# A change to a kernel

A Trainium2 kernel in raw Bass. Each change is traced through the code before it is run; then its result is given, and at the end why.

## The inputs

From the reference program:

~~~python
D_MODEL = 1024
BATCH = 1
SEQ = 256
DEPTH = 2
DEC_BATCH = 1
DEC_SEQ = 32
PAST_LEN = 512
CHUNK = 64
MIX_WIDTH = D_MODEL
C_CONV = MIX_WIDTH // 2
CONV_WIDTH = 31
N_HEADS = 8
HEAD_DIM = (MIX_WIDTH - C_CONV) // N_HEADS
ATT_WIDTH = N_HEADS * HEAD_DIM
N_IDX_HEADS = 8
IDX_DIM = 64
MAX_TOPK = 256
Q_BLOCK = 128
D_FF = 2816
ROPE_THETA = 10000.0
EPS = 1e-6
ATT_SCALE = HEAD_DIM ** -0.5
IDX_SCALE = IDX_DIM ** -0.5
IDX_HEAD_SCALE = N_IDX_HEADS ** -0.5
IN_COLS = 2 * C_CONV + 3 * ATT_WIDTH + N_IDX_HEADS * IDX_DIM + IDX_DIM + N_IDX_HEADS
kernel_name = 'hymba_conformer_dsa_stream_step'
_drawn_inputs = setup_inputs
def setup_inputs(seed: int = 0) -> dict:
    key = jax.random.key(seed)
    ks = jax.random.split(key, 24)
    f32 = jnp.float32
    def nrm(k, shape, scale):
        return jax.random.normal(k, shape, f32) * scale
    def gain(k, shape):
        return 1.0 + 0.02 * jax.random.normal(k, shape, f32)
    return {
        'x_prompt': nrm(ks[0], (BATCH, SEQ, D_MODEL), 1.0),
        'x_sample': nrm(ks[1], (DEC_BATCH, DEC_SEQ, D_MODEL), 1.0),
        'cache_k': nrm(ks[2], (DEPTH, DEC_BATCH, PAST_LEN, N_HEADS, HEAD_DIM), 1.0),
        'cache_v': nrm(ks[3], (DEPTH, DEC_BATCH, PAST_LEN, N_HEADS, HEAD_DIM), 1.0),
        'cache_kidx': nrm(ks[4], (DEPTH, DEC_BATCH, PAST_LEN, IDX_DIM), 1.0),
        'state_conv': nrm(ks[5], (DEPTH, DEC_BATCH, CONV_WIDTH - 1, C_CONV), 0.5),
        'ffn1_norm_pre': gain(ks[6], (DEPTH, D_MODEL)),
        'ffn1_norm_post': gain(ks[7], (DEPTH, D_MODEL)),
        'ffn1_w_up': nrm(ks[8], (DEPTH, D_MODEL, 2 * D_FF), D_MODEL ** -0.5),
        'ffn1_w_down': nrm(ks[9], (DEPTH, D_FF, D_MODEL), D_FF ** -0.5),
        'mix_norm_pre': gain(ks[10], (DEPTH, D_MODEL)),
        'mix_norm_post': gain(ks[11], (DEPTH, D_MODEL)),
        'w_in': nrm(ks[12], (DEPTH, D_MODEL, IN_COLS), D_MODEL ** -0.5),
        'conv_w': nrm(ks[13], (DEPTH, CONV_WIDTH, C_CONV), CONV_WIDTH ** -0.5),
        'conv_b': nrm(ks[14], (DEPTH, C_CONV), 0.02),
        'conv_ln_g': gain(ks[15], (DEPTH, C_CONV)),
        'conv_ln_b': nrm(ks[16], (DEPTH, C_CONV), 0.02),
        'w_out': nrm(ks[17], (DEPTH, MIX_WIDTH, D_MODEL), MIX_WIDTH ** -0.5),
        'ffn2_norm_pre': gain(ks[18], (DEPTH, D_MODEL)),
        'ffn2_norm_post': gain(ks[19], (DEPTH, D_MODEL)),
        'ffn2_w_up': nrm(ks[20], (DEPTH, D_MODEL, 2 * D_FF), D_MODEL ** -0.5),
        'ffn2_w_down': nrm(ks[21], (DEPTH, D_FF, D_MODEL), D_FF ** -0.5),
    }
def setup_inputs(seed=0):
    import zlib
    import numpy as np
    out = dict(_drawn_inputs(seed))
    spreads = {}
    factors = {'ffn2_norm_pre': 3.009, 'ffn2_norm_post': 3.907}
    for name, (base, spread) in spreads.items():
        noise = np.random.default_rng([zlib.crc32(name.encode()), seed]).standard_normal(out[name].shape)
        drawn = base * np.exp(spread * noise) if base else spread * noise
        out[name] = __import__('jax').numpy.asarray(drawn.astype(out[name].dtype))
    for name, factor in factors.items():
        out[name] = (out[name] * factor).astype(out[name].dtype)
    return out
~~~

## The kernel

This version passes the check below. Parts that the changes do not touch are left out, as marked.

~~~python
from contextlib import ExitStack
import numpy as np
import concourse.bass as bass
from concourse import mybir
F32 = mybir.dt.float32
F32R = mybir.dt.float32r
ALU = mybir.AluOpType
ACT = mybir.ActivationFunctionType
AX_X = mybir.AxisListType.X
P = 128
D = 1024
SEQ = 256
DEC = 32
T = SEQ + DEC
PAST = 512
SKEYS = PAST + DEC
DEPTH = 2
DFF = 2816
KD = D // P
KF = DFF // P
CC = 512
CT = CC // P
TAPS = 31
HIST = TAPS - 1
HEADS = 8
HD = 64
# ... lines 27 to 35 left out
TOK = [(0, 128), (128, 128), (256, 32)]
# ... lines 37 to 39 left out
WIDX = 2 * HD + HEADS
EXT = HIST + SEQ + HIST + DEC
CO = EXT - HIST
# ... lines 43 to 50 stand in the diff
    return (f // 2) * U_LAYER + (f % 2) * (U_UP + U_DOWN + U_IN + U_OUT)
def mix_unit(m):
    return m * U_LAYER + U_UP + U_DOWN
def gain(n, l, c):
    return (n * DEPTH + l) * KD + c
def cvec(n, l, ct):
    return 6 * DEPTH * KD + (n * DEPTH + l) * CT + ct
def build(nc, ins, consts, outs):
    (y_prompt, y_sample, prompt_k, prompt_v, prompt_ki, prompt_conv,
     sample_k, sample_v, sample_ki, sample_conv) = outs
    with ExitStack() as ctx:
# ... lines 62 to 64 left out
        at = [0]
        def sb(name, shape, dt=F32):
            size = int(np.prod(shape[1:])) * 4
            t = nc.alloc_sbuf_tensor_at(name, list(shape), dt, offset=BASE + at[0])
            at[0] += (size + 31) // 32 * 32
            assert at[0] <= SIZE - 64, (name, at[0])
            return t
        def sem(name):
            return ctx.enter_context(nc.semaphore(name))
# ... lines 74 to 77 left out
        hh = sb("hh", [P, KD, T], F32R)
        hl = sb("hl", [P, KD, T], F32R)
        y = sb("y", [P, KD * T])
        cinv = sb("cinv", [P, CO])
        accx = sb("accx", [P, T])
        sq = sb("sq", [P, 2, T])
        ysq = sb("ysq", [P, 2 * T])
        acc = sb("acc", [P, T])
        root = sb("root", [P, T])
# ... lines 87 to 92 stand in the diff
        ghi = sb("ghi", [P, KF * T], F32R)
        glo = sb("glo", [P, KF * T], F32R)
        g_end = at[0]
        proj_at = at[0]
        proj = sb("proj", [P, 24 * T])
        ident = sb("ident", [P, P])
        ones = sb("ones", [P, P])
# ... lines 100 to 102 left out
        par = sb("par", [P, 120])
        taps = sb("taps", [P, DEPTH * CT * TAPS])
        ext = sb("ext", [P, CT, EXT])
        kiT = sb("kiT", [P, T])
# ... lines 107 to 115 left out
        stat = sb("stat", [P, 10 * 8])
        statein = sb("statein", [HIST, CC])
# ... lines 118 to 129 stand in the diff
        ropb = sb("ropb", [P, T])
        kc_at = at[0]
# ... lines 132 to 134 left out
        kirow = sb("kirow", [P, 3, HD])
        assert at[0] <= g_end, at[0] - g_end
        at[0] = g_at
        kTs = sb("kTs", [P, 4, SKEYS])
# ... lines 139 to 146 stand in the diff
        yc = sb("yc", [P, CT, CO])
        crow = sb("crow", [HIST, 2, CC])
        assert at[0] <= proj_at + Q * T * 4
        at[0] = g_at
        xrow = sb("xrow", [P, 3, D])
        prow = sb("prow", [120, P])
        trow = sb("trow", [TAPS, DEPTH * CC])
        ps = ctx.enter_context(nc.psum_tensor("ps", [P, 8 * 512], F32))
        def bank(b, rows=slice(0, P), lo=0, n=T):
            return ps[rows, 512 * b + lo:512 * b + lo + n]
# ... lines 157 to 165 left out
        w_used = sem("w_used")
        x_ready = sem("x_ready")
# ... lines 168 to 172 left out
        hh_ready = sem("hh_ready")
        hl_ready = sem("hl_ready")
# ... lines 175 to 179 left out
        glo_ready = sem("glo_ready")
        ysq_ready = sem("ysq_ready")
        y_saved = sem("y_saved")
        acc_ready = sem("acc_ready")
        ss_done = sem("ss_done")
        proj_saved = sem("proj_saved")
        tail_in = sem("tail_in")
        tail_hi = sem("tail_hi")
        tail_lo = sem("tail_lo")
# ... lines 189 to 210 left out
        u_ready = sem("u_ready")
        st_T = sem("st_T")
        st_ready = sem("st_ready")
# ... lines 214 to 219 stand in the diff
        csq_used = sem("csq_used")
        croot_ready = sem("croot_ready")
# ... lines 222 to 227 left out
        krow_T = sem("krow_T")
# ... lines 229 to 235 left out
        pv_done = sem("pv_done")
# ... lines 237 to 242 left out
        act_chain = sem("act_chain")
# ... lines 244 to 249 left out
        def _(sp):
# ... lines 251 to 259 left out
            def down_step(f, i):
                w = w_of[f % 2][1]
                u = ffn_unit(f) + U_UP
                for r in range(6):
                    d, part = divmod(r, 3)
                    load(r % 2, u + 12 * i + 2 * r - 2,
                         strip_view(w, f // 2, part * 8 * P, PARTS[part] * P, (2 * i + d) * STRIP), PARTS[part])
            def in_step(m, i, c0):
                u = mix_unit(m)
                load(0, u + 4 * i - 2, strip_view("w_in", m, 0, D, c0))
                load(1, u + 4 * i, strip_view("w_in", m, 0, D, c0 + STRIP))
# ... lines 271 to 295 left out
        def _(act):
            n_chain = [0]
            def link(ins_):
                n_chain[0] += 1
                ins_.then_inc(act_chain, 1)
                act.wait_ge(act_chain, n_chain[0])
            def split_hi(unit, raw_slot, split_slot, half, raw_count, n=8, old=True):
                act.wait_ge(loaded[raw_slot], 16 * raw_count)
                if old:
                    act.wait_ge(w_used, unit - 3)
                act.activation(whi[:, split_slot, 0:n, :], raw[:, raw_slot, 0:n, half * P:(half + 1) * P],
                               ACT.Copy).then_inc(hi_ready, 1)
            def split_quad(u0, i, rel, down_raw=None, old=True):
                q, half = divmod(rel, 2)
                split_hi(u0 + 4 * i + rel, q, rel, half, u0 // 4 + i + 1, 8, old)
            def split_x(s, hq, g):
                for c in range(KD):
                    act.wait_ge(x_ready, 8 * s + c + 1)
                    act.activation(hh[:, c, :], x[:, c, :], ACT.Copy, scale=par[:, g + c:g + c + 1]).then_inc(hh_ready, 1)
# ... lines 315 to 317 left out
            def pre_root(s):
                act.wait_ge(sx_done, s + 1)
                act.activation(root[:], bank(6), ACT.Sqrt, bias=epsc[:, 0:1], scale=1.0 / D).then_inc(root_ready, 1)
            def post_root(s, half_step):
                k = 4.0 if half_step else 1.0
                act.wait_ge(ss_done, s + 1)
                act.activation(root[:], bank(6), ACT.Sqrt, bias=epsc[:, 1:2] if half_step else epsc[:, 0:1],
# ... lines 325 to 331 stand in the diff
                link(act.activation(stat[:, 79:80], epsc[:, 0:1], ACT.Sqrt))
# ... lines 333 to 349 stand in the diff
                sqrt_table()
                ud = u + U_UP
                def ahead(i, j, last):
                    jj = j + 4
                    if jj < 12:
                        r, half = divmod(jj, 2)
                        split_hi(ud + 12 * i + jj, r % 2, jj % 4, half, ud // 4 + 3 * i + r // 2 + 1, PARTS[r % 3])
                    elif not last:
                        r, half = divmod(jj - 12, 2)
                        split_hi(ud + 12 * i + jj, r % 2, jj % 4, half, ud // 4 + 3 * i + 3 + r // 2 + 1, 8)
# ... lines 360 to 368 stand in the diff
                else:
                    down_step(0, False)
                    down_step(1, True)
                post_root(s, True)
            def mixer(m, s):
                u = mix_unit(m)
                act.wait_ge(tail_in, 48 * (m + 1))
                act.activation(wthi[:], wtail[:], ACT.Copy).then_inc(tail_hi, 1)
                def in_step(i, first):
                    for j in range(4):
# ... lines 379 to 386 stand in the diff
                act.activation(wiT[:], bank(5, slice(0, HEADS)), ACT.Copy).then_inc(tail_saved, 1)
                act.wait_ge(kidx_T, m + 1)
                act.activation(kiTs[:, 0:PAST], bank(5, n=PAST), ACT.Copy).then_inc(kiTs_ready, 1)
                for hp in range(4):
                    act.wait_ge(kcT_done, 4 * m + hp + 1)
                    act.activation(kTs[:, hp, 0:PAST], bank(hp, n=PAST), ACT.Copy).then_inc(kTs_ready, 1)
                act.wait_ge(rope_done, 13 * m + 5)
                act.activation(kiTs[:, PAST:SKEYS], kiT[:, SEQ:T], ACT.Copy).then_inc(kiTs_ready, 1)
                for g in range(2):
                    act.wait_ge(lgS_done, 2 * m + g + 1)
                    act.activation(relS[:, g, :], bank(2 * g, n=SKEYS), ACT.Relu, scale=HD ** -0.5).then_inc(relS_ready, 1)
                for h in range(HEADS):
# ... lines 399 to 401 left out
                    act.activation(relP[:, h % 2, :], bank(6 + h % 2, n=384), ACT.Relu,
                                   scale=HD ** -0.5).then_inc(rel_ready, 1)
                with act.Fori(1, 4) as i:
                    in_step(i, False)
                act.wait_ge(st_T, m + 1)
                act.activation(ext[:, :, HIST + SEQ:HIST + SEQ + HIST],
# ... lines 408 to 415 stand in the diff
                                   scale=rtok[0:n, tt:tt + 1]).then_inc(vrow_ready, 1)
                for hp in range(4):
                    act.wait_ge(rope_done, 13 * m + 5 + 4 + hp + 1)
                    act.activation(kTs[:, hp, PAST:SKEYS], proj[:, (K + hp) * T + SEQ:(K + hp + 1) * T],
                                   ACT.Copy).then_inc(kTs_ready, 1)
                def softmax_exp(n):
                    act.wait_ge(max_ready, 10 * m + n + 1)
                    spans = [(0, SKEYS)] if n < 2 else [(0, P), (P, 384)]
                    for j, (a, b) in enumerate(spans):
                        last = act.activation(prob[:, n % 2, a:b], prob[:, n % 2, a:b], ACT.Exp,
                                              bias=stat[:, 8 * n + 2 + j:8 * n + 3 + j],
                                              accum_out=stat[:, 8 * n + 4 + j:8 * n + 5 + j])
                    last.then_inc(exp_ready, 1)
                def save_pT(n):
# ... lines 430 to 432 left out
                    if n < 2:
                        act.activation(probT[:, n % 2, 0:512], bank(4, n=512), ACT.Copy)
                        act.activation(probT[0:DEC, n % 2, 512:640], bank(5, slice(0, DEC), n=P),
                                       ACT.Copy).then_inc(pT_ready, 1)
                    else:
                        act.activation(probT[:, n % 2, 0:384], bank(4 + n % 2, n=384), ACT.Copy).then_inc(pT_ready, 1)
                def save_att(n):
                    if n == 1:
                        act.wait_ge(pv_done, 10 * m + 2)
                        act.activation(y[:, 4 * T:8 * T].rearrange("p (c t) -> p c t", c=4)[:, :, SEQ:T],
                                       bank(7, n=P).rearrange("p (c t) -> p c t", c=4), ACT.Copy).then_inc(att_saved, 1)
                    elif n % 2:
                        hp = (n - 2) // 2
# ... lines 446 to 456 stand in the diff
                        for ct in range(CT):
                            act.wait_ge(dev_ready, 4 * m + ct + 1)
                            if ct >= 2:
                                act.wait_ge(csq_used, 4 * m + ct - 1)
                            act.activation(y[:, (ct % 2) * CO:(ct % 2 + 1) * CO], yc[:, ct, :],
                                           ACT.Square).then_inc(csq_ready, 1)
                    if n == 8:
                        act.wait_ge(csq_used, 4 * m + 4)
                        act.activation(cinv[:], bank(3, n=CO), ACT.Sqrt, bias=epsc[:, 0:1],
                                       scale=1.0 / CC).then_inc(croot_ready, 1)
                save_att(9)
                for ct in range(CT):
                    act.wait_ge(cn_ready, 4 * m + ct + 1)
                    for src, dst, n in ((0, 0, SEQ), (SAMPLE_AT, SEQ, DEC)):
                        last = act.activation(y[:, ct * T + dst:ct * T + dst + n], yc[:, ct, src:src + n], ACT.Silu,
                                              bias=par[:, cvec(2, m, ct):cvec(2, m, ct) + 1],
                                              scale=par[:, cvec(1, m, ct):cvec(1, m, ct) + 1])
                    link(last)
                    act.activation(hh[:, ct, :], y[:, ct * T:(ct + 1) * T], ACT.Copy).then_inc(hh_ready, 1)
                sqrt_table()
                for g in range(2):
                    act.wait_ge(crow_T, 2 * m + g + 1)
                    act.activation(crow[:, g, :], bank(2 * g + 1, slice(0, HIST), n=CC), ACT.Copy).then_inc(crow_ready, 1)
                for tt, b in enumerate((0, 2, 1)):
                    n = TOK[tt][1]
                    act.wait_ge(krow_T, 4 * m + tt + 1)
                    act.activation(krow[0:n, tt, :], bank(b, slice(0, n), n=CC), ACT.Copy).then_inc(krow_ready, 1)
                act.wait_ge(krow_T, 4 * m + 4)
                for tt, (t0, n) in enumerate(TOK):
                    last = act.activation(kirow[0:n, tt, :], bank(3, slice(0, n), HD * tt, HD), ACT.Copy)
                last.then_inc(krow_ready, 1)
# ... lines 488 to 495 stand in the diff
            for name, dst in (("ident", ident), ("swap", swap), ("cosT", cosT), ("sinT", sinT), ("stack", stack)):
                act.dma_start(dst[:], consts[name]).then_inc(const_in, 16)
            for n, name in enumerate(("ffn1_norm_pre", "ffn1_norm_post", "mix_norm_pre", "mix_norm_post",
                                      "ffn2_norm_pre", "ffn2_norm_post")):
                r = gain(n, 0, 0)
                act.dma_start(prow[r:r + DEPTH * KD, :], ins[name].rearrange("l (c p) -> (l c) p", p=P)).then_inc(par_in, 16)
            for n, name in enumerate(("conv_b", "conv_ln_g", "conv_ln_b")):
                r = cvec(n, 0, 0)
                act.dma_start(prow[r:r + DEPTH * CT, :], ins[name].rearrange("l (c p) -> (l c) p", p=P)).then_inc(par_in, 16)
# ... lines 505 to 508 left out
            act.activation(taps[:], bank(5, n=DEPTH * CT * TAPS), ACT.Copy).then_inc(par_ready, 1)
# ... lines 510 to 520 left out
            for n in range(6):
                tt, half = divmod(n, 2)
                act.wait_ge(yT_done, n + 1)
                k = TOK[tt][1]
                act.activation(xrow[0:k, tt, half * 512:(half + 1) * 512], bank(n, slice(0, k), n=512),
                               ACT.Copy).then_inc(yrow_ready, 1)
        @block.vector
        def _(dve):
            n_chain = [0]
            def link(ins_):
                n_chain[0] += 1
                ins_.then_inc(dve_chain, 1)
                dve.wait_ge(dve_chain, n_chain[0])
            def split_lo(unit, raw_slot, split_slot, half, n=8):
                dve.wait_ge(hi_ready, unit + 1)
                cols = slice(half * P, (half + 1) * P)
                dve.tensor_tensor(wlo[:, split_slot, 0:n, :], raw[:, raw_slot, 0:n, cols],
                                  whi[:, split_slot, 0:n, :].bitcast(F32), ALU.subtract).then_inc(lo_ready, 1)
            def split_quad(u0, i, rel):
                q, half = divmod(rel, 2)
                split_lo(u0 + 4 * i + rel, q, rel, half)
            def low_x(hq, g, c):
                dve.wait_ge(hh_ready, 8 * hq + c + 1)
                dve.scalar_tensor_tensor(out=hl[:, c, :], in0=x[:, c, :], scalar=par[:, g + c:g + c + 1],
                                         in1=hh[:, c, :].bitcast(F32), op0=ALU.mult, op1=ALU.subtract).then_inc(hl_ready, 1)
            def rms_x(s):
                dve.wait_ge(root_ready, 2 * s + 1)
                dve.reciprocal(rinv[:], root[:]).then_inc(r_ready, 1)
                dve.wait_ge(r_ready, s + 1)
            def clear_acc(s):
# ... lines 551 to 557 stand in the diff
                link(dve.reciprocal(rinv[:], root[:]))
                dve.wait_ge(y_saved, 8 * s + 8)
                for c in range(KD):
                    k = slice((c % 2) * T, (c % 2 + 1) * T)
                    link(dve.scalar_tensor_tensor(out=upd[:, k], in0=y[:, c * T:(c + 1) * T],
                                                  scalar=par[:, g + c:g + c + 1], in1=rinv[:],
                                                  op0=ALU.mult, op1=ALU.mult))
                    dve.tensor_tensor(x[:, c, :], x[:, c, :], upd[:, k], ALU.add).then_inc(x_ready, 1)
                    if hq_next is not None and c >= 1:
                        low_x(hq_next, g_next, c - 1)
                if hq_next is not None:
# ... lines 569 to 581 stand in the diff
                                          ghi[:, bass.ds((2 * i + j) * T, T)].bitcast(F32),
                                          ALU.subtract).then_inc(glo_ready, 1)
                    for j in range(2):
                        dve.wait_ge(w_used, u + 4 * i + 2 + j + 1)
                        if not first:
                            dve.wait_ge(glo_ready, KF * f + 2 * i + j - 1)
                        dve.tensor_tensor(gt[:, j * T:(j + 1) * T], bank(b0[2 + j]), rinv[:],
                                          ALU.mult).then_inc(up_ready, 1)
                        dve.wait_ge(up_ready, KF * f + 2 * i + j + 1)
                        dve.wait_ge(silu_ready, KF * f + 2 * i + j + 1)
                        dve.tensor_tensor(gt[:, j * T:(j + 1) * T], gt[:, j * T:(j + 1) * T],
                                          sil[:, j * T:(j + 1) * T], ALU.mult).then_inc(gt_ready, 1)
                        split_quad(u + 4, i, 2 + j)
                        low(j)
                up_step(0, True)
                with dve.Fori(1, UP_STEPS) as i:
                    up_step(i, False)
                ud = u + U_UP
                clear_acc(s)
# ... lines 601 to 618 stand in the diff
                if k:
                    dve.wait_ge(rope_done, 13 * m + k)
                link(dve.tensor_tensor(ropa[:], tile, cosR[:], ALU.mult))
                link(dve.tensor_tensor(ropb[:], bank(b), sinR[:], ALU.mult))
                dve.tensor_tensor(tile, ropa[:], ropb[:], ALU.add).then_inc(rope_done, 1)
            def top_k(rows, a, b, k):
                for _ in range(k // 8):
# ... lines 626 to 631 stand in the diff
                for k in range(4):
                    rope(m, k, proj[:, (QI + k) * T:(QI + k + 1) * T], 6 + k % 2)
                rope(m, 4, kiT[:], 6)
                dve.wait_ge(wi_T, m + 1)
                dve.tensor_copy(rtok[:, 0:2], bank(4, lo=24, n=2))
                link(dve.tensor_copy(rtok[0:DEC, 2:3], bank(4, slice(0, DEC), 26, 1)))
                for tt, (t0, n) in enumerate(TOK):
                    last = dve.tensor_scalar(wrow[0:n, 8 * tt:8 * tt + 8], bank(4, slice(0, n), 8 * tt, 8),
# ... lines 640 to 662 left out
                dve.tensor_copy(score[0:DEC, 384:928], bank(4, slice(0, DEC), n=SKEYS)).then_inc(scoreS_saved, 1)
# ... lines 664 to 680 left out
                dve.tensor_tensor(ext[:, :, HIST:HIST + SEQ], pa[:, :, 0:SEQ], pg[:, :, 0:SEQ], ALU.mult)
                dve.tensor_tensor(ext[:, :, EXT - DEC:EXT], pa[:, :, SEQ:T], pg[:, :, SEQ:T],
                                  ALU.mult).then_inc(u_ready, 1)
# ... lines 684 to 703 stand in the diff
                    dve.wait_ge(s_done, 10 * m + n + 1)
                    if n >= 2:
# ... lines 706 to 708 left out
                    for j, (a, b) in enumerate(spans):
# ... lines 710 to 725 left out
                def low_mix(k, c):
                    dve.wait_ge(hh_ready, 8 * (4 * m + 2) + k + 1)
                    dve.tensor_tensor(hl[:, c, :], y[:, c * T:(c + 1) * T], hh[:, c, :].bitcast(F32),
                                      ALU.subtract).then_inc(hl_ready, 1)
                softmax_max(0)
                for n in range(10):
# ... lines 732 to 735 left out
                    if n == 6:
                        dve.wait_ge(mu_done, m + 1)
                        for ct in range(CT):
                            dve.scalar_tensor_tensor(out=yc[:, ct, :], in0=bank(1, n=CO), scalar=-1.0 / CC,
                                                     in1=yc[:, ct, :], op0=ALU.mult, op1=ALU.add).then_inc(dev_ready, 1)
# ... lines 741 to 744 left out
                for ct in range(CT):
                    dve.tensor_tensor(yc[:, ct, :], yc[:, ct, :], cinv[:], ALU.mult).then_inc(cn_ready, 1)
                low_mix(3, 7)
# ... lines 748 to 754 stand in the diff
            dve.memset(epsc[:, 0:1], EPS)
            dve.memset(epsc[:, 1:2], 4.0 * EPS)
            dve.memset(ext[:, :, 0:HIST], 0.0).then_inc(ms_ready, 1)
            dve.wait_ge(par_ready, 1)
            for c in range(KD):
                dve.wait_ge(x_T, c + 1)
                dve.tensor_copy(x[:, c, :], bank(c % 4)).then_inc(x_ready, 1)
# ... lines 762 to 766 left out
            for l in range(DEPTH):
                ffn(2 * l, 3 * l, gain(1, l, 0), 4 * l + 1, gain(2, l, 0))
                mixer(l, 3 * l + 1, gain(3, l, 0), 4 * l + 3, gain(4, l, 0))
                dve.wait_ge(lo_ready, ffn_unit(2 * l + 1) + 4)
                ffn(2 * l + 1, 3 * l + 2, gain(5, l, 0), *((4 * l + 4, gain(0, l + 1, 0)) if l < DEPTH - 1 else (None, None)))
        @block.gpsimd
        def _(pool):
            def split_lo(unit, raw_slot, split_slot, half):
                pool.wait_ge(hi_ready, unit + 1)
                cols = slice(half * P, (half + 1) * P)
                pool.tensor_tensor(wlo[:, split_slot, :, :], raw[:, raw_slot, :, cols],
                                   whi[:, split_slot, :, :].bitcast(F32), ALU.subtract).then_inc(lo_ready, 1)
# ... lines 779 to 781 left out
            def sum_x(s):
                pool.wait_ge(sq_ready, 8 * s + 1)
                pool.memset(accx[:], 0.0).then_inc(accx_ready, 2)
                for c in range(KD):
                    pool.wait_ge(sq_ready, 8 * s + c + 1)
                    pool.wait_ge(accx_ready, 10 * s + c + 2)
                    pool.tensor_tensor(accx[:], accx[:], sq[:, c % 2, :], ALU.add).then_inc(accx_ready, 1)
# ... lines 789 to 812 stand in the diff
                pool.dma_start(sample_conv[m, 0], crow[:, 1, :]).then_inc(rows_out, 16)
                for ready, need, buf, pr, sa in ((vrow_ready, 3 * m + 3, vrow, prompt_v, sample_v),
# ... lines 815 to 824 left out
            pool.wait_ge(rows_out, 16 * 8 * DEPTH)
        @block.tensor
        def _(pe):
            def triple(out, slot, k, hi, lo, start, stop):
                pe.matmul(out, wlo[:, slot, k, :], hi, start=start, stop=False)
                pe.matmul(out, whi[:, slot, k, :], lo, start=False, stop=False)
                return pe.matmul(out, whi[:, slot, k, :], hi, start=False, stop=stop)
# ... lines 832 to 845 stand in the diff
                    pe.wait_ge(lo_ready, u + 4 * i + rel + 1)
                    pe.wait_ge(gr_ready if rel < 2 else up_ready, KF * f + 2 * i + rel % 2 - 1)
                    for k in range(KD):
                        last = triple(bank(rel), rel, k, hh[:, k, :], hl[:, k, :], k == 0, k == KD - 1)
                    last.then_inc(w_used, 1)
            def down_step(f, s, i, first):
                ud = ffn_unit(f) + U_UP
                for d in range(2):
                    for part in range(3):
                        for col in range(2):
                            j = 6 * d + 2 * part + col
                            pe.wait_ge(lo_ready, ud + 12 * i + j + 1)
                            if part == 0:
                                if first:
                                    pe.wait_ge(gr_ready if d == 0 else up_ready, KF * f + KF)
                                else:
                                    pe.wait_ge(y_saved, 8 * s + 4 * i + 2 * d + col - 3)
                            if first and d == 0 and col == 0:
                                pe.wait_ge(glo_ready, KF * f + 8 * part + PARTS[part])
                            for k in range(PARTS[part]):
                                kk = 8 * part + k
                                last = triple(bank(2 * d + col), j % 4, k, ghi[:, kk * T:(kk + 1) * T],
# ... lines 868 to 885 stand in the diff
                        o = bank(b, slice(0, n))
                        pe.matmul(o, wtlo[:, k, c0:c0 + n], hh[:, k, :], start=(k == 0), stop=False)
                        pe.matmul(o, wthi[:, k, c0:c0 + n], hl[:, k, :], start=False, stop=False)
                        last = pe.matmul(o, wthi[:, k, c0:c0 + n], hh[:, k, :], start=False, stop=(k == KD - 1))
# ... lines 890 to 945 left out
                def in_step(i):
                    for rel in range(4):
                        pe.wait_ge(lo_ready, u + 4 * i + rel + 1)
                        pe.wait_ge(proj_saved, 24 * m + 4 * i + rel - 3)
                        for k in range(KD):
                            last = triple(bank(rel), rel, k, hh[:, k, :], hl[:, k, :], k == 0, k == KD - 1)
                        last.then_inc(w_used, 1)
# ... lines 953 to 974 left out
                for tt, (t0, n) in enumerate(TOK):
                    for c in range(4):
                        o = (V + c) * T + t0
# ... lines 978 to 984 stand in the diff
                def conv_var():
                    for ct in range(CT):
                        pe.wait_ge(csq_ready, 4 * m + ct + 1)
                        pe.matmul(bank(3, n=CO), ones[:], y[:, (ct % 2) * CO:(ct % 2 + 1) * CO], start=(ct == 0),
                                  stop=(ct == CT - 1)).then_inc(csq_used, 1)
# ... lines 990 to 1066 left out
                pe.wait_ge(croot_ready, m + 1)
                for g, c0 in enumerate((SEQ, EXT - HIST)):
# ... lines 1069 to 1096 stand in the diff
            for j in range(DEPTH * CT):
                last = pe.transpose(bank(5, lo=TAPS * j, n=TAPS), trow[:, j * P:(j + 1) * P], ident[0:TAPS, 0:TAPS])
            last.then_inc(par_T, 1)
            pe.wait_ge(x_in, 32)
            for c in range(KD):
                if c >= 4:
                    pe.wait_ge(x_ready, c - 3)
# ... lines 1104 to 1112 left out
            pe.wait_ge(x_ready, 8 * 6 + 8)
            for n in range(6):
                tt, half = divmod(n, 2)
                t0, k = TOK[tt]
# ... lines 1117 to 1125 left out
def shape_constants():
# ... lines 1127 to 1137 left out
    return {"ident": np.eye(P, dtype=f), "swap": swap, "stack": np.tile(np.eye(DEC, dtype=f), (4, 1)),
# ... lines 1139 to 1156 left out
~~~

## The check

Each version is built for the chip and then run in the instruction-level simulator with its race detector on. The run must end, and the outputs must be finite and agree with the reference within bounds. A version can fail by a data race, a semaphore race, a deadlock, NaN or inf, wrong values, a read of memory that it has not written, or a refusal by the build. The simulator fills memory that was never written with NaN and refuses most reads of bytes that still belong to an earlier tile. The race detector takes semaphore waits and drains, with what follows from them, as order. Queue order serves between TensorE's matmuls and transposes, except in the row-tile case below; on another engine it does not order a compute instruction's write after an earlier compute instruction's read, whatever the distance. It also counts as data races, when nothing orders them, two engines on one PSUM bank and 32-partition quadrant, reads included; two matmuls from different row tiles of one tiling mode into one bank and quadrant; and two Pool instructions in which different Q7 cores both read or both write the same 16 partitions, the cores being counted from each operand's start partition. A wait on an engine's compute instruction covers its earlier compute instructions. Most reads of SBUF or PSUM bytes last written under another tensor's name are refused, padding included.

## Change 1, to the kernel above

~~~diff
--- before.py
+++ after.py
@@ -43,8 +43,11 @@
 SAMPLE_AT = SEQ + HIST
 U_UP, U_DOWN, U_IN, U_OUT = 4 * UP_STEPS, 24, 24, 8
 U_LAYER = 2 * (U_UP + U_DOWN) + U_IN + U_OUT
-CONV_EARLY = 76
+CV = CT - 1
+CONV_FIRST = 12
+CONV_EARLY = 30
 CONV_ITEM = 10
+MERGED = 5
 PARTS = (8, 8, 6)
 QI, A, G, Q, K, V = 0, 4, 8, 12, 16, 20
 def ffn_unit(f):
@@ -87,6 +90,7 @@
         rinv = sb("rinv", [P, T])
         shared_a = at[0]
         upd = sb("upd", [P, 2 * T])
+        tail_at = at[0]
         sil = sb("sil", [P, 2 * T])
         gt = sb("gt", [P, 2 * T])
         g_at = at[0]
@@ -118,12 +122,12 @@
         cosR = sb("cosR", [P, T])
         sinR = sb("sinR", [P, T])
         at[0] = g_at
-        wtail = sb("wtail", [P, KD, WIDX])
         wthi = sb("wthi", [P, KD, WIDX], F32R)
         wtlo = sb("wtlo", [P, KD, WIDX], F32R)
         rel_at = at[0]
         relP = sb("relP", [P, 2, 384])
         relS = sb("relS", [P, 2, SKEYS])
+        kidx_at = at[0]
         kidx = sb("kidx", [P, 4, 2 * HD])
         kiTs = sb("kiTs", [P, SKEYS])
         ropa = sb("ropa", [P, T])
@@ -139,8 +143,14 @@
         at[0] = rel_at
         prob = sb("prob", [P, 2, SKEYS])
         maskS = sb("maskS", [P, SKEYS])
+        at[0] = kidx_at
+        prod = sb("prod", [P, 3, CO])
+        assert at[0] <= kc_at
         at[0] = kc_at
         krow = sb("krow", [P, 3, CC])
+        at[0] = tail_at
+        wtail = sb("wtail", [P, KD, WIDX])
+        assert at[0] <= g_at
         at[0] = shared_a
         probT = sb("probT", [P, 2, 640])
         at[0] = proj_at + A * T * 4
@@ -214,6 +224,8 @@
         crow_T = sem("crow_T")
         crow_ready = sem("crow_ready")
         conv_ready = sem("conv_ready")
+        prod_ready = sem("prod_ready")
+        pconv_ready = sem("pconv_ready")
         mu_done = sem("mu_done")
         dev_ready = sem("dev_ready")
         csq_ready = sem("csq_ready")
@@ -325,7 +337,7 @@
                                scale=k / D).then_inc(root_ready, 1)
             def save_y(s, c, b, slot, unit):
                 act.wait_ge(w_used, unit + 1)
-                act.wait_ge(acc_ready, 10 * s + c + 1)
+                act.wait_ge(acc_ready, 9 * s + c + 1)
                 act.activation(ysq[:, slot * T:(slot + 1) * T], bank(b), ACT.Square).then_inc(ysq_ready, 1)
                 act.activation(y[:, bass.ds(c * T, T)], bank(b), ACT.Copy).then_inc(y_saved, 1)
             def sqrt_table():
@@ -333,17 +345,21 @@
             def ffn(f, s):
                 u = ffn_unit(f)
                 def up_step(i, first):
+                    if first:
+                        split_quad(u + 4, i, 0)
+                        split_quad(u + 4, i, 1)
+                        pre_root(s)
                     for j in range(2):
                         act.wait_ge(gr_ready, KF * f + 2 * i + j + 1)
                         act.activation(sil[:, j * T:(j + 1) * T], sil[:, j * T:(j + 1) * T],
                                        ACT.Silu).then_inc(silu_ready, 1)
-                        split_quad(u + 4, i, j)
+                        if not first:
+                            split_quad(u + 4, i, j)
                     for j in range(2):
                         split_quad(u + 4, i, 2 + j)
                         act.wait_ge(gt_ready, KF * f + 2 * i + j + 1)
                         act.activation(ghi[:, bass.ds((2 * i + j) * T, T)], gt[:, j * T:(j + 1) * T],
                                        ACT.Copy).then_inc(ghi_ready, 1)
-                pre_root(s)
                 up_step(0, True)
                 with act.Fori(1, UP_STEPS) as i:
                     up_step(i, False)
@@ -360,9 +376,9 @@
                 def down_step(i, last):
                     for d in range(2):
                         for j in range(6):
+                            if j >= 4:
+                                save_y(s, 4 * i + 2 * d + j - 4, 2 * d + j - 4, j - 4, ud + 12 * i + 6 * d + j)
                             ahead(i, 6 * d + j, last)
-                        for col in range(2):
-                            save_y(s, 4 * i + 2 * d + col, 2 * d + col, col, ud + 12 * i + 6 * d + 4 + col)
                 if f < 2 * DEPTH - 1:
                     with act.Fori(0, 2) as i:
                         down_step(i, False)
@@ -379,8 +395,9 @@
                         act.wait_ge(w_used, u + 4 * i + j + 1)
                         act.activation(proj[:, bass.ds((4 * i + j) * T, T)], bank(j), ACT.Copy).then_inc(proj_saved, 1)
                         split_quad(u + 4, i, j)
+                        if first and j == 1:
+                            pre_root(s)
                 in_step(0, True)
-                pre_root(s)
                 act.wait_ge(tail_done, 2 * m + 1)
                 act.activation(kiT[:], bank(4), ACT.Copy).then_inc(tail_saved, 1)
                 act.wait_ge(tail_done, 2 * m + 2)
@@ -408,8 +425,22 @@
                                bank(5, n=CT * HIST).rearrange("p (c t) -> p c t", c=CT), ACT.Copy).then_inc(st_ready, 1)
                 act.wait_ge(glu_r, m + 1)
                 act.activation(proj[:, G * T:Q * T], proj[:, G * T:Q * T], ACT.Sigmoid).then_inc(sig_ready, 1)
-                with act.Fori(4, 6) as i:
-                    in_step(i, False)
+                def products(first, last_):
+                    for k in range(first, min(last_, TAPS)):
+                        c = (m * CT + CV) * TAPS + k
+                        if k == 0:
+                            act.wait_ge(u_ready, m + 1)
+                            ins_ = act.activation(yc[:, CV, :], ext[:, CV, 0:CO], ACT.Identity, scale=taps[:, c:c + 1],
+                                                  bias=par[:, cvec(0, m, CV):cvec(0, m, CV) + 1])
+                        else:
+                            if k > 3:
+                                act.wait_ge(pconv_ready, m * (TAPS - 1) + k - 3)
+                            ins_ = act.activation(prod[:, k % 3, :], ext[:, CV, k:k + CO], ACT.Copy,
+                                                  scale=taps[:, c:c + 1])
+                        ins_.then_inc(prod_ready, 1)
+                in_step(4, False)
+                products(0, 4)
+                in_step(5, False)
                 for tt, (t0, n) in enumerate(TOK):
                     act.wait_ge(vrow_T, 3 * m + tt + 1)
                     act.activation(vrow[0:n, tt, :], bank(tt, slice(0, n), n=CC), ACT.Copy,
@@ -446,11 +477,13 @@
                         act.wait_ge(pv_done, 10 * m + n + 1)
                         link(act.activation(y[:, (4 + hp) * T:(4 + hp) * T + SEQ], bank(6 + hp % 2, n=SEQ), ACT.Copy))
                         act.activation(hh[:, 4 + hp, :], y[:, (4 + hp) * T:(5 + hp) * T], ACT.Copy).then_inc(hh_ready, 1)
+                products(4, 7)
                 softmax_exp(0)
                 for n in range(10):
                     if n < 9:
                         softmax_exp(n + 1)
                     save_pT(n)
+                    products(7 + 4 * n, 11 + 4 * n)
                     if n >= 1:
                         save_att(n - 1)
                     if n == 7:
@@ -488,8 +521,11 @@
                 uo = u + U_IN
                 for i in range(2):
                     for j in range(4):
-                        split_quad(uo + 4, i, j)
+                        if i == 0:
+                            split_quad(uo + 4, i, j)
                         save_y(s, 4 * i + j, j if i else 4 + j, j % 2, uo + 4 * i + j)
+                        if i:
+                            split_quad(uo + 4, i, j)
                 post_root(s, False)
             act.dma_start(xrow[:, 0:2, :], ins["x_prompt"][0].rearrange("(j p) d -> p j d", p=P)).then_inc(x_in, 16)
             act.dma_start(xrow[0:DEC, 2, :], ins["x_sample"][0]).then_inc(x_in, 16)
@@ -551,7 +587,7 @@
                 dve.memset(acc[:], 0.0).then_inc(acc_ready, 2)
             def add_sq(s, c, slot):
                 dve.wait_ge(ysq_ready, 8 * s + c + 1)
-                dve.wait_ge(acc_ready, 10 * s + c + 2)
+                dve.wait_ge(acc_ready, 9 * s + c + 2)
                 dve.tensor_tensor(acc[:], acc[:], ysq[:, slot * T:(slot + 1) * T], ALU.add).then_inc(acc_ready, 1)
             def residual(s, g, hq_next, g_next):
                 dve.wait_ge(root_ready, 2 * s + 2)
@@ -569,13 +605,17 @@
                     low_x(hq_next, g_next, KD - 1)
             def ffn(f, s, g, hq_next, g_next):
                 u = ffn_unit(f)
-                rms_x(s)
                 def up_step(i, first):
+                    if first:
+                        split_quad(u + 4, i, 0)
+                        split_quad(u + 4, i, 1)
+                        rms_x(s)
                     b0 = (4, 5, 7, 3) if first else (0, 1, 2, 3)
                     for j in range(2):
                         dve.wait_ge(w_used, u + 4 * i + j + 1)
                         dve.tensor_tensor(sil[:, j * T:(j + 1) * T], bank(b0[j]), rinv[:], ALU.mult).then_inc(gr_ready, 1)
-                        split_quad(u + 4, i, j)
+                        if not first:
+                            split_quad(u + 4, i, j)
                     def low(j):
                         dve.wait_ge(ghi_ready, KF * f + 2 * i + j + 1)
                         dve.tensor_tensor(glo[:, bass.ds((2 * i + j) * T, T)], gt[:, j * T:(j + 1) * T],
@@ -601,18 +641,15 @@
                 def down_step(i, last):
                     for d in range(2):
                         for j in range(6):
+                            c = 4 * i + 2 * d + j - 4
+                            if j >= 4 and c < KD - 1:
+                                add_sq(s, c, j - 4)
                             jj = 6 * d + j + 4
                             r, half = divmod(jj % 12, 2)
                             if jj < 12 or not last:
                                 split_lo(ud + 12 * i + jj, r % 2, jj % 4, half, PARTS[r % 3] if jj < 12 else 8)
-                        for col in range(2):
-                            add_sq(s, 4 * i + 2 * d + col, col)
-                if f < 2 * DEPTH - 1:
-                    with dve.Fori(0, 2) as i:
-                        down_step(i, False)
-                else:
-                    down_step(0, False)
-                    down_step(1, True)
+                down_step(0, False)
+                down_step(1, f == 2 * DEPTH - 1)
                 residual(s, g, hq_next, g_next)
             def rope(m, k, tile, b):
                 dve.wait_ge(rope_mm, 13 * m + k + 1)
@@ -626,6 +663,8 @@
                     link(dve.max(m8[rows, :], score[rows, a:b]))
                     link(dve.match_replace(score[rows, a:b], m8[rows, :], score[rows, a:b], TAKEN))
             def mixer(m, s, g, hq_next, g_next):
+                dve.wait_ge(tail_hi, m + 1)
+                dve.tensor_tensor(wtlo[:], wtail[:], wthi[:].bitcast(F32), ALU.subtract).then_inc(tail_lo, 1)
                 rms_x(s)
                 dve.tensor_tensor(cosR[:], cosT[:], rinv[:], ALU.mult)
                 link(dve.tensor_tensor(sinR[:], sinT[:], rinv[:], ALU.mult))
@@ -684,20 +723,21 @@
                 dve.wait_ge(u_ready, m + 1)
                 dve.wait_ge(st_ready, m + 1)
                 def conv(first, last_):
-                    for k, ct in (divmod(j, CT) for j in range(first, min(last_, TAPS * CT))):
+                    for k, ct in (divmod(j, CV) for j in range(first, min(last_, TAPS * CV))):
                         w = taps[:, (m * CT + ct) * TAPS + k:(m * CT + ct) * TAPS + k + 1]
                         src = ext[:, ct, k:k + CO]
                         if k == 0:
                             ins_ = dve.tensor_scalar(yc[:, ct, :], src, w, par[:, cvec(0, m, ct):cvec(0, m, ct) + 1],
                                                      ALU.mult, ALU.add)
                         else:
-                            dve.wait_ge(conv_ready, (m * TAPS + k - 1) * CT + ct + 1)
+                            dve.wait_ge(conv_ready, (m * TAPS + k - 1) * CV + ct + 1)
                             ins_ = dve.scalar_tensor_tensor(out=yc[:, ct, :], in0=src, scalar=w, in1=yc[:, ct, :],
                                                             op0=ALU.mult, op1=ALU.add)
                         ins_.then_inc(conv_ready, 1)
+                conv(0, CONV_FIRST)
                 for k in range(5, 9):
                     rope(m, k, proj[:, (Q + k - 5) * T:(Q + k - 4) * T], 4 + (k - 5))
-                conv(0, CONV_EARLY)
+                conv(CONV_FIRST, CONV_EARLY)
                 for k in range(9, 13):
                     rope(m, k, proj[:, (Q + k - 5) * T:(Q + k - 4) * T], 4 + (k - 9))
                 def softmax_max(n):
@@ -748,7 +788,7 @@
                 for ct in range(CT):
                     low_mix(4 + ct, ct)
                 clear_acc(s)
-                for c in range(KD):
+                for c in range(KD - 1):
                     add_sq(s, c, c % 2)
                 residual(s, g, hq_next, g_next)
             dve.memset(ones[:], 1.0)
@@ -789,24 +829,28 @@
             sum_x(0)
             for m in range(DEPTH):
                 u = mix_unit(m)
-                sum_x(3 * m + 1)
-                pool.wait_ge(x_ready, 8 * (3 * m + 1) + 8)
+                pool.wait_ge(glo_ready, KF * (2 * m + 1))
                 w_in = ins["w_in"][m].rearrange("(k p) n -> p k n", p=P)
                 for d, (c0, n) in ((0, (KI_COL, HD)), (HD, (KI_COL, HD)), (2 * HD, (KI_COL + HD, HEADS))):
                     with nc.allow_non_contiguous_dma(reason="8 head-weight columns"):
                         pool.dma_start(wtail[:, :, d:d + n], w_in[:, :, c0:c0 + n]).then_inc(tail_in, 16)
+                sum_x(3 * m + 1)
+                pool.wait_ge(x_ready, 8 * (3 * m + 1) + 8)
                 kix = ins["cache_kidx"][m, 0].rearrange("(j p) d -> p j d", p=P)
                 pool.dma_start(kidx[:, :, 0:HD], kix).then_inc(kidx_in, 16)
                 pool.dma_start(kidx[:, :, HD:2 * HD], kix).then_inc(kidx_in, 16)
                 pool.dma_start(kc[:], ins["cache_k"][m, 0].rearrange("(j p) h d -> p j (h d)", p=P)).then_inc(kc_in, 16)
                 pool.dma_start(vc[:], ins["cache_v"][m, 0].rearrange("(j p) h d -> p j (h d)", p=P)).then_inc(vc_in, 16)
                 pool.dma_start(statein[:], ins["state_conv"][m, 0]).then_inc(state_in, 16)
-                pool.wait_ge(tail_hi, m + 1)
-                pool.tensor_tensor(wtlo[:], wtail[:], wthi[:].bitcast(F32), ALU.subtract).then_inc(tail_lo, 1)
                 pool.wait_ge(lo_ready, u + 4)
                 step(u + 4, 0)
                 with pool.Fori(1, 6) as i:
                     step(u + 4, i)
+                for k in range(1, TAPS):
+                    pool.wait_ge(prod_ready, m * TAPS + k + 1)
+                    if k > 1:
+                        pool.wait_ge(pconv_ready, m * (TAPS - 1) + k - 1)
+                    pool.tensor_tensor(yc[:, CV, :], yc[:, CV, :], prod[:, k % 3, :], ALU.add).then_inc(pconv_ready, 1)
                 step(u + U_IN + 4, 0)
                 pool.wait_ge(crow_ready, 2 * m + 2)
                 pool.dma_start(prompt_conv[m, 0], crow[:, 0, :]).then_inc(rows_out, 16)
@@ -832,14 +876,27 @@
             def sum_squares(s):
                 pe.wait_ge(accx_ready, 10 * s + 10)
                 pe.matmul(bank(6), ones[:], accx[:], start=True, stop=True).then_inc(sx_done, 1)
-            def first_step(u0, hq, banks, order=range(KD)):
+            def sum_y(s):
+                pe.wait_ge(acc_ready, 9 * s + 9)
+                pe.matmul(bank(6), ones[:], acc[:], start=True, stop=False)
+                pe.wait_ge(ysq_ready, 8 * s + 8)
+                pe.matmul(bank(6), ones[:], ysq[:, T:2 * T], start=False, stop=True).then_inc(ss_done, 1)
+            def first_step(u0, hq, banks, order=range(KD), s=None, between=None):
                 pe.wait_ge(lo_ready, u0 + 4)
-                for n, k in enumerate(order):
+                for n, k in enumerate(order[:MERGED]):
                     pe.wait_ge(hl_ready, 8 * hq + n + 1)
                     for rel in range(4):
-                        last = triple(bank(banks[rel]), rel, k, hh[:, k, :], hl[:, k, :], n == 0, n == KD - 1)
-                        if n == KD - 1:
-                            last.then_inc(w_used, 1)
+                        triple(bank(banks[rel]), rel, k, hh[:, k, :], hl[:, k, :], n == 0, False)
+                if between is not None:
+                    between()
+                for rel in range(4):
+                    for n, k in enumerate(order[MERGED:], MERGED):
+                        if rel == 0:
+                            pe.wait_ge(hl_ready, 8 * hq + n + 1)
+                        last = triple(bank(banks[rel]), rel, k, hh[:, k, :], hl[:, k, :], False, n == KD - 1)
+                    last.then_inc(w_used, 1)
+                    if rel == 1 and s is not None:
+                        sum_squares(s)
             def up_step(f, i):
                 u = ffn_unit(f)
                 for rel in range(4):
@@ -868,18 +925,15 @@
                                               glo[:, kk * T:(kk + 1) * T], kk == 0, kk == KF - 1)
                             last.then_inc(w_used, 1)
             def ffn(f, s, hq):
-                first_step(ffn_unit(f), hq, (4, 5, 7, 3))
-                sum_squares(s)
+                first_step(ffn_unit(f), hq, (4, 5, 7, 3), s=s)
                 with pe.Fori(1, UP_STEPS) as i:
                     up_step(f, i)
                 down_step(f, s, 0, True)
                 down_step(f, s, 1, False)
-                pe.wait_ge(acc_ready, 10 * s + 10)
-                pe.matmul(bank(6), ones[:], acc[:], start=True, stop=True).then_inc(ss_done, 1)
+                sum_y(s)
             def mixer(m, s, hq):
                 u = mix_unit(m)
-                first_step(u, hq, (0, 1, 2, 3))
-                sum_squares(s)
+                first_step(u, hq, (0, 1, 2, 3), s=s)
                 pe.wait_ge(tail_lo, m + 1)
                 for b, c0, n in ((4, 0, P), (5, P, HEADS)):
                     for k in range(KD):
@@ -978,7 +1032,8 @@
                         last = pe.transpose(bank(tt, slice(0, n), c * P, P), proj[:, o:o + n], ident[:])
                     last.then_inc(vrow_T, 1)
                 def conv_mean():
-                    pe.wait_ge(conv_ready, (m + 1) * TAPS * CT)
+                    pe.wait_ge(conv_ready, (m + 1) * TAPS * CV)
+                    pe.wait_ge(pconv_ready, (m + 1) * (TAPS - 1))
                     for ct in range(CT):
                         last = pe.matmul(bank(1, n=CO), ones[:], yc[:, ct, :], start=(ct == 0), stop=(ct == CT - 1))
                     last.then_inc(mu_done, 1)
@@ -1069,28 +1124,30 @@
                     for ct in range(CT):
                         last = pe.transpose(bank(2 * g + 1, slice(0, HIST), ct * P, P), ext[:, ct, c0:c0 + HIST], ident[:])
                     last.then_inc(crow_T, 1)
-                for tt, b in enumerate((0, 2, 1)):
+                def key_rows(tt, b):
                     t0, n = TOK[tt]
-                    if tt == 2:
-                        pe.wait_ge(crow_ready, 2 * m + 1)
                     for c in range(4):
                         o = (K + c) * T + t0
                         last = pe.transpose(bank(b, slice(0, n), c * P, P), proj[:, o:o + n], ident[:])
                     last.then_inc(krow_T, 1)
-                pe.wait_ge(crow_ready, 2 * m + 2)
-                for tt, (t0, n) in enumerate(TOK):
-                    last = pe.transpose(bank(3, slice(0, n), HD * tt, HD), kiT[0:HD, t0:t0 + n], ident[0:HD, 0:HD])
-                last.then_inc(krow_T, 1)
+                def last_rows():
+                    pe.wait_ge(crow_ready, 2 * m + 2)
+                    key_rows(2, 1)
+                    for tt, (t0, n) in enumerate(TOK):
+                        last = pe.transpose(bank(3, slice(0, n), HD * tt, HD), kiT[0:HD, t0:t0 + n], ident[0:HD, 0:HD])
+                    last.then_inc(krow_T, 1)
+                key_rows(0, 0)
+                key_rows(1, 2)
                 uo = u + U_IN
-                first_step(uo, 4 * m + 2, (4, 5, 6, 7), (4, 5, 6, 7, 0, 1, 2, 3))
+                pe.wait_ge(hh_ready, 8 * (4 * m + 2) + 4)
+                first_step(uo, 4 * m + 2, (4, 5, 6, 7), (4, 5, 6, 7, 0, 1, 2, 3), between=last_rows)
                 pe.wait_ge(krow_ready, 4 * m + 4)
                 for rel in range(4):
                     pe.wait_ge(lo_ready, uo + 4 + rel + 1)
                     for k in range(KD):
                         last = triple(bank(rel), rel, k, hh[:, k, :], hl[:, k, :], k == 0, k == KD - 1)
                     last.then_inc(w_used, 1)
-                pe.wait_ge(acc_ready, 10 * s + 10)
-                pe.matmul(bank(6), ones[:], acc[:], start=True, stop=True).then_inc(ss_done, 1)
+                sum_y(s)
             pe.wait_ge(const_in, 16 * 5)
             pe.wait_ge(par_in, 16 * 10)
             pe.transpose(bank(7, n=120), prow[:], ident[0:120, 0:120])
~~~

### Trace

1. Hunks in order.
- Constants: `CV = 3`, `CONV_FIRST`, `CONV_EARLY = 30`, `MERGED = 5`.
- Layout: `wtail` moves from `g_at` onto `sil`/`gt`; `prod` is laid on `kidx_at`.
- Semaphores: `prod_ready` and `pconv_ready` are new.
- ACT: `acc_ready` counts 9 per stage. `pre_root` and the `save_y` calls move. `products` computes conv channel tile 3.
- DVE: it splits before `rms_x`, adds seven squares instead of eight, unrolls the down loop, takes over `wtlo`, and convolves three channel tiles.
- Pool: the `wtail` DMA is issued earlier, and 30 adds into `yc[:, CV, :]` are new.
- PE: `sum_y`, a split `first_step`, `conv_mean` with two waits, and reordered key rows.

2. Space. `sil` and `gt` are 2·288·4 = 2304 B each, 4608 in all; `wtail` is 8·136·4 = 4352, so it fits below `g_at`. `prod` is 3·318·4 = 3816, against 2048 (`kidx`) + 2176 (`kiTs`) = 4224. It therefore stays off `ropa`, which DVE uses during the ropes. `wthi` + `wtlo` is now 8704 B from `g_at`, and `kTs` is 4·544·4 = 8704, so `kTs` newly covers all of `wtlo`.

3. Can ACT overwrite `wtlo` through `kTs` while PE reads it? ACT writes `kTs[:, hp, 0:PAST]` after `act.wait_ge(tail_done, 2 * m + 2)`, which follows both tail groups. DVE's write of `wtlo` precedes those through `tail_lo`. The order holds.

4. `wtail` against `sil`/`gt`. Pool waits `glo_ready, KF * (2 * m + 1)`: 22 for m=0, 66 for m=1, the full counts of ffn 0 and ffn 2. `low` reads `gt` last and has itself waited `ghi_ready`, so ACT's `gt` reads are covered; `sil` is read before `gt_ready`. Of `upd`, `sil` and `gt`, the ffn residual writes only `upd`. `probT` (5120 B from `shared_a`) also overlaps `wtail`, but it is written long after `tail_lo`.

5. `wthi` and `wtlo` lie on `ghi`, which PE reads in the down projection. ACT reaches `wthi` after `post_root`, hence after `ss_done`; DVE waits `tail_hi`. Three DMAs give 48 per layer, matching `tail_in, 48 * (m + 1)`. Pool waits for nothing from the mixer before issuing them, and DVE has finished its `low_x` calls, so its new wait blocks nobody needed here.

6. `acc_ready`: clear gives 2 and c=0..6 give 7, hence 9. At s=1, c=0 waits 11 (9+2), c=6 waits 17, and `sum_y` waits 18. ACT's c=7 waits 9s+8, which means adds 0..5 are done, so slot 1 (last read by c=5) is free. The c=7 square goes to slot 1 in both callers (`j - 4 = 1`, `j % 2 = 1`), and PE reads `ysq[:, T:2 * T]` after `ysq_ready, 8 * s + 8`. Slot 1's next write is after ACT's own `ss_done` wait. The total is still complete.

7. Bank 6 in the mixer: `save_y` c=2 reads it. PE's `sum_y` starts after the c=6 add, which waited for an ACT square later than that copy. No bank conflict.

8. The moved `save_y`, i=0, d=0, j=4: it waits `w_used` ud+5, whose split was made by `ahead` at j=0. At j=5 it is ud+6, split at j=1. Middle, d=1, j=4: unit 10, split at 6+0. Last, i=1, d=1, j=5: unit 23, c=7, bank 3. DVE's add precedes only a split four units further on. There is no cycle. DVE's `c < KD - 1` has a Python integer because its loop is unrolled.

9. `first_step`: n=0 has start for each bank, n=1..4 are merged, n=5..7 run per bank with stop at 7. Four `w_used` increments follow, in order. ACT `split_hi(u+4)` waits u+1 and `split_hi(u+5)` waits u+2, both before PE's `sum_squares` after rel 1. `pre_root` therefore waits for something PE does without ACT's help. DVE's two splits need only those hi halves. Its sum sits in bank 6, apart from 4, 5, 7, 3 and 0..3.

10. `products`, k=0: `yc[:, CV, :]` lies on dead `A` columns. `u_ready` comes from the last GLU multiply, covering DVE's reads. Is ACT's own write of the state columns of `ext` ordered before its reads? It stands before the sigmoid in ACT's queue; DVE's multiply needs the sigmoid's result. The line waiting on `sig_ready` is left out, but its value chain leads through `u_ready`. The operands are per-partition scale and bias, which the Trainium skill's ScalarE page allows as `[128,1]` pointers.

11. `prod` slots: k=1,2,3 use 1,2,0. k=4 (slot 1) waits `pconv_ready` 30m+1, the add of k=1. k=30 waits 30m+27, its slot's previous reader. Pool's add k waits `prod_ready` 31m+k+1 and, for k>1, 30m+k-1, so its read-modify-write chain is ordered. `prod` covers `kidx` and part of `kiTs`; ACT has waited `lgS_done, 2 * m + 2`, which covers the last use of `kiTs`, and `kidx_T`.

12. Could Pool and ACT block each other? Pool's last `step(u + 4, 5)` needs the hi halves from `in_step(5)`, which follows `products(0, 4)`; those four wait only on `u_ready`. `products(4, 7)` comes after `in_step(5)`, when Pool can enter the add loop. In the item loop, n=0 gives k=7..10, n=5 gives 27..30, and later ranges are empty.

13. DVE conv counts: 31·3 = 93 items. k=1, ct=0 waits (31m)·3+1; the last wait is (31m+29)·3+3. PE waits (m+1)·93 and (m+1)·30, matching totals. After 30 early items 63 remain, seven items of ten if the left-out loop line uses `CONV_ITEM` per n, so the last falls at n=6; formerly 48 ended at n=4. DVE waits `mu_done` in n=6. Whether PE calls `conv_mean` late enough is in left-out lines; the printed wait at n=6 fits it.

14. Key rows. `first_step` into banks 4..7 formerly came after `crow_ready`; now `hh_ready, 8 * (4 * m + 2) + 4` guards it. That increment is the fourth attention tile, after ACT's reads of banks 4..7 in `save_pT` and `save_att`. `last_rows` waits `crow_ready` 2m+2 before rewriting banks 1 and 3. ACT reaches `crow` after all four conv `hh` copies, and PE issued `crow_T` before, so the hl wait of n=4 cannot close a ring. ACT's third row copy waits for `last_rows`, then `krow_ready` 4m+4 frees 0..3.

15. Out projection on ACT: i=0 splits uo+4+j after `w_used` uo+j+1. i=1 saves after uo+5+j and splits uo+8+j after the same count. `step(u + U_IN + 4, 0)` now follows Pool's adds, which finish before `conv_mean`, so nothing waits backwards.

16. Weighing. The riskiest new access is the `prod` ring on `kidx`/`kiTs`; `act.wait_ge(pconv_ready, m * (TAPS - 1) + k - 3)` closes its reuse, and the `lgS_done` wait its first write. The residual doubt is a deadlock at the unseen place of `conv_mean`. No fault was followed to an end in printed lines; the forecast is a pass.

Verdict before the run: it passes the check (chance of passing: 77 in 100).

### Result

The version passed the check.

## Why change 1 passed

A near version failed with a data race:

~~~text
PsumBankConflict: PSUM bank conflict (core 0): PE WRITE(ps) and the earlier Activation READ(ps) both use PSUM bank 7, partitions 0-31, and nothing orders them: the earlier instruction is Activation instruction #337 and engine PE is only synchronized with Activation instructions through #336.
Prior Instruction I-1225 : ACT Activation wait:S[pv_done]>=10 out=[dt.float32@y_55_set+2016:[[2304, 128], [1, 256]]] in=[dt.float32@ps_set+3584:[[4096, 128], [1, 256]], 0, 1, 0] func=ActivationFunctionType.Copy  update:S[act_chain]++1
[cut]
~~~

From that version to this one:

~~~diff
--- before.py
+++ after.py
@@ -1140,4 +1140,5 @@
                 key_rows(1, 2)
                 uo = u + U_IN
+                pe.wait_ge(hh_ready, 8 * (4 * m + 2) + 4)
                 first_step(uo, 4 * m + 2, (4, 5, 6, 7), (4, 5, 6, 7, 0, 1, 2, 3), between=last_rows)
                 pe.wait_ge(krow_ready, 4 * m + 4)
~~~

The easiest place to break is the out projection's start. The old code waited `pe.wait_ge(crow_ready, 2 * m + 2)` before `first_step(uo, ...)`; ACT makes those `crow` copies after `save_att(9)`, so the wait also protected banks 4 to 7. The change moves it into `last_rows`, which runs as `between`, after the first five k-tiles have already been written to all four banks.

The added `pe.wait_ge(hh_ready, 8 * (4 * m + 2) + 4)` replaces it. For m=0 it waits for 20, the increment of the fourth attention tile, issued behind the linked copy out of bank 7.

The near version lacks only this line. Its message names an ACT Copy waiting `pv_done` 10: input offset 3584 = 7·512 is bank 7, output offset 2016 = 7·288 is `y` tile 7, so it is `save_att(9)` with hp=3. PE was ordered only through the preceding ACT instruction. The cut message does not name the PE write; it is likely the first matmul into bank 7 in `first_step`.

The deciding rule comes from the check's text and the message, and the Trainium skill's PSUM page agrees: two engines on one bank and quadrant need an order, reads included.

The trace in hindsight. The forecast was right, and step 14 decided it: it names the lost `crow_ready` protection and the `hh_ready` wait that replaces it. Step 10 is false in "lies on dead `A` columns": `yc[:, CV, :]` spans bytes 3816 to 5088 from `A`, whose four tiles end at 4608, so its last 480 bytes lie on `G`. The closure survives, since `u_ready` follows the multiply that reads both `pa` and `pg`. Steps 10 and 13 rested partly on left-out lines (the `sig_ready` wait, the `CONV_ITEM` loop, the place of `conv_mean`). The pass settles step 16's deadlock doubt for the simulator; a chip was not run.

To carry over. When a semaphore wait is moved later into a callback, list every PSUM bank it also protected, and check that the matmuls now issued before it have another wait covering the other engine's last read of those banks.
